# A change to a kernel

A Trainium2 kernel in Tile. Each change is traced through the code before it is run; then its result is given, and at the end why.

## The inputs

From the reference program:

~~~python
D_MODEL = 1024
BATCH = 1
SEQ = 256
DEPTH = 1
CTX_LEN = 256
GRID_W = 64
HEAD_DIM = 64
GQA_HEADS = 8
GQA_KV_HEADS = 2
GQA_GROUP = GQA_HEADS // GQA_KV_HEADS
DIFF_HEADS = 4
DIFF_V_DIM = 2 * HEAD_DIM
MIX_WIDTH = GQA_HEADS * HEAD_DIM + DIFF_HEADS * DIFF_V_DIM
A_Q_COLS = GQA_HEADS * HEAD_DIM
A_KV_COLS = GQA_KV_HEADS * HEAD_DIM
B_QK_COLS = DIFF_HEADS * 2 * HEAD_DIM
B_V_COLS = DIFF_HEADS * DIFF_V_DIM
QKV_COLS = A_Q_COLS + 2 * A_KV_COLS + 2 * B_QK_COLS + B_V_COLS
Q_BLOCK = 128
ROPE_THETA = 10000.0
N_EXPERTS = 32
TOP_K = 4
D_FF = D_MODEL
SWIGLU_ALPHA = 1.702
SWIGLU_LIMIT = 7.0
EXPERT_BLOCK = 128
N_MOD = 6
EPS = 1e-6
DEPTH_2 = 2
N_MIXERS = 2
N_RET = (DEPTH_2 + 1) // 2
N_S5 = DEPTH_2 // 2
RET_HEADS = 4
RET_DK = D_MODEL // RET_HEADS
RET_DV = 2 * RET_DK
RET_QK = RET_HEADS * RET_DK
RET_V = RET_HEADS * RET_DV
RET_PROJ = 2 * RET_QK + 2 * RET_V
RET_CHUNK = 128
ROPE_BASE = 10000.0
S5_GROUP = 16
S5_GROUPS = D_MODEL // S5_GROUP
S5_STATE = 64
def setup_inputs(seed=0):
    out = dict(first_inputs(seed))
    for name, value in second_inputs(seed + 1).items():
        if name != "x":
            out[name + "_2"] = value
    return out
def setup_inputs(seed=0):
    import zlib
    import numpy as np
    out = dict(_drawn_inputs(seed))
    spreads = {}
    factors = {'g_attn': 3.538,
     'gqa_q_norm': 8.0,
     'gqa_k_norm': 8.0,
     'b_router': 3.978,
     'b_in': 8.0,
     'b_out': 8.0,
     's5_lam_re_2': 64.0,
     's5_log_dt_2': 16.211,
     's5_b_re_2': 25.743,
     's5_b_im_2': 24.979,
     's5_c_re_2': 23.706,
     's5_c_im_2': 28.024,
     'ffn_conv_b_2': 5.172,
     'final_norm_g_2': 7.944,
     'diff_subln': 3.825,
     's5_lam_im_2': 5.839}
    for name, (base, spread) in spreads.items():
        noise = np.random.default_rng([zlib.crc32(name.encode()), seed]).standard_normal(out[name].shape)
        drawn = base * np.exp(spread * noise) if base else spread * noise
        out[name] = __import__('jax').numpy.asarray(drawn.astype(out[name].dtype))
    for name, factor in factors.items():
        out[name] = (out[name] * factor).astype(out[name].dtype)
    return out
~~~

## The kernel

This version passes the check below. Parts that the changes do not touch are left out, as marked.

~~~python
from contextlib import ExitStack
import concourse.bass as bass
import concourse.tile as tile
from concourse import mybir
from concourse._compat import with_exitstack
from concourse.masks import make_identity
F32 = mybir.dt.float32
F32R = mybir.dt.float32r
I32 = mybir.dt.int32
U32 = mybir.dt.uint32
ACTF = mybir.ActivationFunctionType
ALU = mybir.AluOpType
AX = mybir.AxisListType
PSUM = bass.MemoryType.PSUM
EPS = 1e-6
NSTAGE = 4
NADA = 2
NMORE = 3
AHEAD = 3
LOW = 500
# ... lines 21 to 28 left out
def bc(ap, dim, n):
    a = list(ap.ap)
    a.insert(dim, [0, n])
    return bass.AP(tensor=ap.tensor, offset=ap.offset, ap=a)
class Ctx:
    pass
class Stream:
    def __init__(self, nc, pool, n, width):
        self.nc, self.pool, self.n, self.width = nc, pool, n, width
        self.sources, self.tiles, self.more = [], {}, None
        self.issued = self.at = 0
        self.held = {}
    def add(self, srcs):
        self.sources += srcs
    def extend(self, pool, n, last):
        self.more = (pool, n, self.issued, last)
    def issue(self, done):
        while self.issued < len(self.sources):
# ... lines 47 to 52 left out
            held.append(i)
# ... lines 54 to 60 left out
    def get(self):
        self.issue(self.at)
        self.at += 1
        return self.tiles.pop(self.at - 1)
class Parts:
    def __init__(self, nc, stream, pool):
        self.nc, self.stream, self.pool = nc, stream, pool
        self.at, self.made, self.ready = 0, {}, 0
    def get(self):
        st = self.stream
        end = 2 * len(st.sources)
        while self.ready < min(self.at + AHEAD + 1, end):
            i, h = divmod(self.ready, 2)
            if h == 0:
                st.issue(i)
                self.raw = st.tiles.pop(i)
            w = self.raw[:, h * 1024:(h + 1) * 1024]
            hi = self.pool.tile([128, 1024], F32R, tag="hi", name="hi")
            lo = self.pool.tile([128, 1024], F32R, tag="lo", name="lo")
            self.nc.scalar.copy(out=hi, in_=w)
            self.nc.vector.tensor_tensor(out=lo, in0=w, in1=hi.bitcast(F32), op=ALU.subtract)
            self.made[self.ready] = (hi, lo)
            self.ready += 1
        st.issue(self.ready // 2)
        self.at += 1
# ... lines 86 to 99 stand in the diff
            for i in cols:
                e.tensor_scalar(out=y[:, i], in0=t[:, i], scalar1=-3.0 * c * c, scalar2=y[:, i], op0=ALU.add, op1=ALU.mult)
        else:
            e.tensor_tensor(out=t, in0=y, in1=y, op=ALU.mult)
            e.tensor_tensor(out=t, in0=t, in1=x, op=ALU.mult)
            e.tensor_scalar(out=t, in0=t, scalar1=-3.0 * c * c, scalar2=None, op0=ALU.add)
            e.tensor_tensor(out=y, in0=y, in1=t, op=ALU.mult)
        c = -2.0 * c ** 3
    e.tensor_scalar(out=y, in0=y, scalar1=1.0 / c, scalar2=None, op0=ALU.mult)
    return y
class Columns:
    def __init__(self, g, cond, out, bias, scales):
        self.g, self.cond, self.out, self.bias, self.scales = g, cond, out, bias, scales
        self.n, self.pool, self.acc = 0, None, None
    def step(self, bank=None):
        g = self.g
        v = g.nc.vector
        blk, h = divmod(self.n % 4, 2)
        if self.n % 4 == 0:
            self.acc = self.pool.tile([128, 1024], F32, tag="acc2", name="acc2")
        dst = self.acc[:, blk * 512:(blk + 1) * 512]
        for k in range(4):
            if k % 2 == 0:
                w = g.wa.get()
            cc = self.cond[:, h * 4 + k:h * 4 + k + 1]
            wk = w[:, k % 2 * 512:(k % 2 + 1) * 512]
            if h == 0 and k == 0:
                v.tensor_scalar(out=dst, in0=wk, scalar1=cc, scalar2=None, op0=ALU.mult)
            else:
                v.scalar_tensor_tensor(out=dst, in0=wk, scalar=cc, in1=dst, op0=ALU.mult, op1=ALU.add)
        self.n += 1
        if self.n % 4 == 0:
            grp = self.n // 4 - 1
            b = bank()
            for m in range(8):
                g.nc.tensor.matmul(out=b[:, m:m + 1], lhsT=self.acc[:, m * 128:(m + 1) * 128], rhs=g.ones[:, :1], start=True, stop=True)
            o = self.out[:, grp * 8:grp * 8 + 8]
            v.tensor_tensor(out=o, in0=b[:, :8], in1=self.bias[:, grp * 8:grp * 8 + 8], op=ALU.add)
            if grp in self.scales:
                v.tensor_scalar(out=o, in0=o, scalar1=1.0, scalar2=None, op0=ALU.add)
def three(pe, o, w, j, a, k, first, last):
    sl = slice(j * 128, (j + 1) * 128)
# ... lines 142 to 148 stand in the diff
            b = bank()
        o = b[:, d % 2 * 256:d % 2 * 256 + 256]
        for k in range(nk):
            if at % 8 == 0:
                w = g.ws.get()
            three(g.nc.tensor, o, w, at % 8, a, k, k == 0, k == nk - 1)
            at += 1
# ... lines 156 to 161 stand in the diff
            g.nc.tensor.matmul(out=o[:, t:t + 1], lhsT=sq[:, k, t * 128:(t + 1) * 128], rhs=g.ones[:, :1], start=(k == 0), stop=(k == n - 1))
def spread(g, pool, r, o):
    d = pool.tile([128, 2, 128], F32, tag="dgs", name="dgs")
    for t in range(2):
        g.nc.vector.tensor_scalar(out=d[:, t], in0=g.ident, scalar1=r[:, t:t + 1], scalar2=None, op0=ALU.mult)
    g.nc.tensor.matmul(out=o, lhsT=g.ones, rhs=d.rearrange("p a b -> p (a b)"), start=True, stop=True)
def attention_block(tc, g):
    nc, A, ws = tc.nc, g.A, g.ws
    v, s, pe = nc.vector, nc.scalar, nc.tensor
    xT1 = g.xT1
    with ExitStack() as es:
        g.wa.pool = es.enter_context(tc.tile_pool(name="wada", bufs=NADA, side="right"))
        s5p = es.enter_context(tc.tile_pool(name="s5p", bufs=1, side="right"))
        ps = es.enter_context(tc.tile_pool(name="ps1", bufs=6, space=PSUM))
        pss = es.enter_context(tc.tile_pool(name="ps1s", bufs=1, space=PSUM))
        sm = es.enter_context(tc.tile_pool(name="sm1", bufs=2))
        c1 = es.enter_context(tc.tile_pool(name="c1", bufs=1))
        def bank(name="b"):
            return ps.tile([128, 512], F32, tag="b", name=name)
        es_h = ExitStack()
        ph = es_h.enter_context(tc.tile_pool(name="ph", bufs=1, side="right"))
        es_x = ExitStack()
        px = es_x.enter_context(tc.tile_pool(name="px", bufs=1, side="right"))
# ... lines 185 to 200 left out
        s.activation(out=e, in_=cv, func=ACTF.Exp, scale=-1.0)
# ... lines 202 to 205 left out
        for b4 in range(4):
            pm = bank("pm")
            for h in range(2):
                w = g.w1.get()
# ... lines 210 to 213 left out
            s.copy(out=row, in_=pm[:2, :])
# ... lines 215 to 217 left out
        mod = c1.tile([128, 16, 2], F32, name="mod")
        v.tensor_tensor(out=mod, in0=pt[:, :32].rearrange("p (m j) -> p m j", j=2),
                        in1=bc(g.pv("b_ada")[:, :16], 2, 2), op=ALU.add)
        v.tensor_scalar(out=mod[:, 8:], in0=mod[:, 8:], scalar1=1.0, scalar2=None, op0=ALU.add)
        v.tensor_tensor(out=mod[:, 8:], in0=mod[:, 8:], in1=bc(g.pv("g_attn"), 2, 2), op=ALU.mult)
        xT = px.tile([128, 8, 512], F32, name="xT")
        ss = c1.tile([128, 4], F32, name="ss")
        toks = [xr[:, 0], xr[:, 1], ct[:, 0], ct[:, 1]]
        for i, t in enumerate(toks):
            s.activation(out=xT[:, 2 * i:2 * i + 2].rearrange("p a b -> p (a b)"), in_=t, func=ACTF.Square, accum_out=ss[:, i:i + 1])
        rs = rsqrt(nc, c1, ss, 4, 1.0 / 1024, "r0")
# ... lines 229 to 231 left out
        for k in range(8):
# ... lines 233 to 235 left out
            s.copy(out=xT[:, k], in_=b)
        for k in range(0, 8, 2):
# ... lines 238 to 240 left out
            s.copy(out=xT1[:, k:k + 2], in_=b.rearrange("p (k t) -> p k t", k=2))
        hh = ph.tile([128, 8, 512], F32R, name="hh")
        hl = ph.tile([128, 8, 512], F32R, name="hl")
        for k in range(8):
            for j in range(2):
                sl = slice(j * 256, (j + 1) * 256)
                s.activation(out=hh[:, k, sl], in_=xT[:, k, sl], func=ACTF.Identity,
                             scale=mod[:, 8 + k, j:j + 1], bias=mod[:, k, j:j + 1])
                v.tensor_scalar(out=xT[:, k, sl], in0=xT[:, k, sl], scalar1=mod[:, 8 + k, j:j + 1],
                                scalar2=mod[:, k, j:j + 1], op0=ALU.mult, op1=ALU.add)
            v.tensor_tensor(out=hl[:, k], in0=xT[:, k], in1=hh[:, k].bitcast(F32), op=ALU.subtract)
        es_x.close()
        g.ada1 = ada = Columns(g, cs[:, 0], g.mod1, g.pv("b_ada")[:, 16:], (2,))
        ada.pool = g.cst
        todo = [16]
        def ada_step(n=1):
            for _ in range(min(n, todo[0])):
                with tc.high_priority(offset=-LOW):
                    ada.step(lambda: pss.tile([128, 512], F32, tag="s", name="pss"))
                todo[0] -= 1
        es_a = es.enter_context(ExitStack())
        pa = es_a.enter_context(tc.tile_pool(name="pa", bufs=1))
        es_t = ExitStack()
        tp = es_t.enter_context(tc.tile_pool(name="tp", bufs=2))
# ... lines 265 to 273 left out
        def rotated(src, out, C, S, nh):
            t1 = tp.tile([128, 512], F32, tag="t1", name="t1", bufs=1)
            t2 = tp.tile([128, 512], F32, tag="t2", name="t2", bufs=1)
            n = nh * 64
            x4 = src.rearrange("p (a h i) -> p a h i", h=2, i=16)
            o4 = t2[:, :n].rearrange("p (a h i) -> p a h i", h=2, i=16)
            S4 = bc(S, 1, nh).rearrange("p n (a h i) -> p n a h i", h=2, i=16)
            v.tensor_tensor(out=t1[:, :n].rearrange("p (n d) -> p n d", d=64),
                            in0=src.rearrange("p (n d) -> p n d", d=64), in1=bc(C, 1, nh), op=ALU.mult)
            for hf in range(2):
                v.tensor_tensor(
                    out=o4[:, :, hf].rearrange("p (n a) i -> p n a i", a=2),
                    in0=x4[:, :, 1 - hf].rearrange("p (n a) i -> p n a i", a=2),
                    in1=S4[:, :, :, hf], op=ALU.mult)
            if out is None:
                out = t1[:, :n]
            v.tensor_tensor(out=out, in0=t1[:, :n], in1=t2[:, :n], op=ALU.add)
            return out
# ... lines 292 to 303 left out
        def project(n, toks):
            bs = {t: bank() for t in toks}
# ... lines 306 to 319 left out
        bs = project(256, (0, 1, 2, 3))
# ... lines 321 to 336 left out
        bs = project(512, (0, 1))
# ... lines 338 to 347 left out
        bs = project(512, (0, 1, 2, 3))
# ... lines 349 to 357 left out
        bs = project(512, (0, 1, 2, 3))
        for t in range(4):
            s.copy(out=vt[:, (t + 2) % 4, 128:], in_=bs[t])
        bs = project(512, (0, 1))
# ... lines 362 to 384 left out
        at = es.enter_context(tc.tile_pool(name="at", bufs=2))
# ... lines 386 to 389 left out
        def soft(b, scale):
            m = at.tile([128, 1], F32, tag="m", name="m")
            v.tensor_reduce(out=m, in_=b, axis=AX.X, op=ALU.max)
            nm = at.tile([128, 1], F32, tag="nm", name="nm")
# ... lines 394 to 471 left out
        with tc.high_priority(offset=-2 * LOW):
# ... lines 473 to 477 left out
        g.ada.pool = g.cst
        for i in range(8):
            with tc.high_priority(offset=-3 * LOW):
                g.ada.step(lambda: pss.tile([128, 512], F32, tag="s", name="pss"))
def router(tc, g, mp, rp, ps):
    nc, A = tc.nc, g.A
    v, s, pe = nc.vector, nc.scalar, nc.tensor
    def bank(name="b"):
        return ps.tile([128, 512], F32, tag="b", name=name)
    hT = rp.tile([128, 8, 256], F32, name="hT")
    sq = rp.tile([128, 8, 256], F32, name="rsq")
    sc = rp.tile([128, 8], F32, name="rsc")
    v.tensor_tensor(out=sc, in0=g.mod1[:, 16:24], in1=g.pv("g_ffn"), op=ALU.mult)
    R = bank()
# ... lines 492 to 502 left out
    g.gate = mp.tile([128, 2, 32], F32, name="gate")
    sel = rp.tile([128, 2, 32], F32, name="sel")
    for t in range(2):
# ... lines 506 to 516 left out
        nm = rp.tile([128, 1], F32, tag=f"nm{t}", name="nm")
# ... lines 518 to 523 left out
        for j in range(4):
            oh = sel[:, t] if j == 0 else rp.tile([128, 32], F32, tag=f"oh{t}", name="oh")
# ... lines 526 to 549 left out
    oh = rp.tile([128, 32], F32, name="coh")
# ... lines 551 to 588 left out
    s.copy(out=gT, in_=b[:32, :256])
# ... lines 590 to 595 left out
def experts(tc, g, mp):
    nc, ws = tc.nc, g.ws
    v, s, pe = nc.vector, nc.scalar, nc.tensor
    NT = 33
    with ExitStack() as es:
# ... lines 601 to 603 left out
        ws.stream.extend(es.enter_context(tc.tile_pool(name="mw", bufs=NMORE)), NMORE, 13 + 33 * 12 - 2)
        ph = es.enter_context(tc.tile_pool(name="pH", bufs=1, space=PSUM))
        pT = es.enter_context(tc.tile_pool(name="pT", bufs=2, space=PSUM))
        py = es.enter_context(tc.tile_pool(name="pY", bufs=2, space=PSUM))
# ... lines 608 to 612 left out
        def gather_sel(e0):
            S = m2.tile([128, 2, 128], F32, tag="S", name="S")
# ... lines 615 to 637 left out
        def up(e, st):
            k, half = divmod(st, 2)
# ... lines 640 to 656 left out
        def bias(e, half):
# ... lines 658 to 660 left out
        def glu(e, what):
            t0, t1 = hT[e, 0], hT.get((e, 1))
# ... lines 663 to 665 left out
                hT[e, 2] = mb.tile([128, 8, 64], F32, tag="sg", name="sg")
# ... lines 667 to 680 left out
                gq[e] = m2.tile([128, 2, 128], F32, tag="gs", name="gs")
# ... lines 682 to 691 left out
        def down(e, k):
            if k == 0:
                yb[e] = [py.tile([128, 512], F32, tag="y", name="yb") for _ in range(2)]
# ... lines 695 to 713 left out
        gb, fb, gq, yb, sb = {}, {}, {}, {}, {}
        gather_sel(0)
        for half in range(2):
# ... lines 717 to 748 left out
def leftovers(tc, g):
    nc, A = tc.nc, g.A
    v, s, pe = nc.vector, nc.scalar, nc.tensor
    with ExitStack() as es:
        lp = es.enter_context(tc.tile_pool(name="lp", bufs=1))
        ps = es.enter_context(tc.tile_pool(name="psl", bufs=4, space=PSUM))
# ... lines 755 to 759 left out
        sg = lp.tile([128, 256], F32, name="lsg")
        oh = lp.tile([128, 32], F32, name="loh")
# ... lines 762 to 828 left out
def angles(tc, g, pool, tp):
# ... lines 830 to 901 left out
    v.tensor_tensor(out=g.fc[:, 1], in0=g.fc[:, 1], in1=tmp, op=ALU.subtract)
    v.tensor_tensor(out=g.fc, in0=g.fc, in1=bc(den, 1, 2), op=ALU.mult)
def s5_powers(tc, g, c, tp):
# ... lines 905 to 910 left out
    for lv in range(6):
        n = 1 << lv
        er, ei = (bc(g.e4[:, lv, j, q0:q0 + 16], 2, n) for j in range(2))
# ... lines 914 to 916 left out
        for o, a, b, op in ((X, x, er, ALU.mult), (t, y, ei, ALU.mult), (X, X, t, ALU.subtract),
                            (Y, x, ei, ALU.mult), (t, y, er, ALU.mult), (Y, Y, t, ALU.add)):
            v.tensor_tensor(out=o, in0=a, in1=b, op=op)
    nc.sync.dma_start(out=g.s5E[c], in_=E)
def s5_parts(tc, g, c, tp, ps):
# ... lines 922 to 931 left out
    fr, fi = (bc(g.fc[:, j, q0:q0 + 4], 2, 16) for j in range(2))
# ... lines 933 to 935 left out
    def powers(u, i0, n, x0, x1, ap, neg):
        ar, ai = (bc(ap[:, :, j, q0:q0 + 4], 3, 16) for j in range(2))
        y0, y1 = bc(x0, 1, n), bc(x1, 1, n)
# ... lines 939 to 941 left out
        tt(u0, u0, t[:, :n], ALU.subtract)
        tt(u1, ar, y1, ALU.mult)
        tt(t[:, :n], ai, y0, ALU.mult)
        if neg:
            u1, tn = (x.rearrange("p n q f -> p (n q f)") for x in (u1, t[:, :n]))
            v.scalar_tensor_tensor(out=u1, in0=u1, scalar=-1.0, in1=tn, op0=ALU.mult, op1=ALU.subtract)
        else:
            tt(u1, u1, t[:, :n], ALU.add)
    R = tp.tile([128, 2, 4, 4, 2, 16], F32, tag="s5R", name="s5R")
    nc.gpsimd.memset(R, 0.0)
# ... lines 952 to 957 left out
    tt(b0, b0, t[:, 0], ALU.subtract)
# ... lines 959 to 962 left out
    with tc.high_priority():
        for j in range(2):
            for h in range(2):
                r = slice(64 * h, 64 * h + 64)
                s.copy(out=R[r, j, :, :, h].rearrange("p q s f -> p s q f"), in_=u[r, j])
    u = tp.tile([128, 2, 4, 4, 16], F32, tag="s5u", name="s5u")
    powers(u, 0, 4, cr, ci, g.ap[:, 1:], True)
    with tc.high_priority():
        for j in range(2):
            for h in range(2):
                r = slice(64 * h, 64 * h + 64)
                ca = CA[j].rearrange("p q (n h f) -> p n q h f", n=5, h=2)[r, :, :, h]
                s.activation(out=ca[:, 0], in_=bcin[r, 2 + j], func=ACTF.Copy, scale=1.0 - 2.0 * j)
                s.copy(out=ca[:, 1:], in_=u[r, j])
        for j in range(2):
            b = ps()
            for q in range(4):
                pe.transpose(out=b[:, q * 128:(q + 1) * 128], in_=R[:, j, q].rearrange("p s h f -> p (s h f)"), identity=g.ident)
            s.copy(out=RT[:, :, j], in_=b.rearrange("p (q m) -> p q m", q=4))
        nc.sync.dma_start(out=g.s5dram[c][:, :2304], in_=o)
        b = ps()
        for q in range(4):
            for j in range(2):
                pe.matmul(out=b[:32, q * 128:(q + 1) * 128], lhsT=R[:, j, q, 3].rearrange("p h f -> p (h f)"), rhs=CA[j][:, q, :128],
                          start=(j == 0), stop=(j == 1))
        K = tp.tile([32, 4, 4, 32], F32, tag="s5K", name="s5K")
        s.copy(out=K, in_=b[:32].rearrange("p (q n m) -> p q n m", q=4, n=4))
        dd = tp.tile([32, 4, 32], F32, tag="s5d", name="s5d")
        tt(dd, bc(g.ident[:32, :32], 1, 4), bc(g.s5d[:, q0:q0 + 4], 2, 32), ALU.mult)
        tt(K[:, :, 0], K[:, :, 0], dd, ALU.add)
        for st in range(4):
            s.copy(out=T[32 * st:32 * st + 32, :, 32 * st:128], in_=K[:, :, :4 - st].rearrange("p q n m -> p q (n m)"))
        nc.sync.dma_start(out=g.s5dram[c][:, 2304:], in_=T.rearrange("p q n -> p (q n)"))
def second_block(tc, g, out):
    nc, A, ws, ada = tc.nc, g.A, g.ws, g.ada
    v, s, pe = nc.vector, nc.scalar, nc.tensor
# ... lines 999 to 1030 stand in the diff
            pe.transpose(out=b[:, j * 128:(j + 1) * 128], in_=g.yacc[:, j % 2, (k + j // 2) * 128:(k + j // 2 + 1) * 128], identity=g.ident)
        for j in range(2):
            x = xT[:, k + j]
# ... lines 1034 to 1061 stand in the diff
            w = ws.get()
            for t in range(2):
                tsl = slice(t * 128, (t + 1) * 128)
                for k in range(2):
                    kk = 2 * u + k
                    for i, (x, y) in enumerate(((a[0], w[0]), (a[0], w[1]), (a[1], w[0]))):
# ... lines 1068 to 1083 stand in the diff
                s.activation(out=cv, in_=gt, func=ACTF.Identity, scale=cw[:, 44 + i:45 + i], bias=g.pv("conv_b")[:, l * 22 + i:l * 22 + i + 1])
                v.scalar_tensor_tensor(out=cv[:, 1:], in0=gt[:, :255], scalar=cw[:, 22 + i:23 + i], in1=cv[:, 1:], op0=ALU.mult, op1=ALU.add)
                v.scalar_tensor_tensor(out=cv[:, 2:], in0=gt[:, :254], scalar=cw[:, i:i + 1], in1=cv[:, 2:], op0=ALU.mult, op1=ALU.add)
                sg = f2.tile([128, 256], F32, tag="sg", name="sg")
                s.activation(out=sg, in_=cv, func=ACTF.Sigmoid)
                v.tensor_tensor(out=cv, in0=b[:, :256], in1=cv, op=ALU.mult)
                v.tensor_tensor(out=cv, in0=cv, in1=sg, op=ALU.mult)
# ... lines 1091 to 1123 stand in the diff
                              start=(c == 0), stop=(c == 1))
            v.tensor_tensor(out=sd[:, 0], in0=b[:, :256], in1=dec[:, h], op=ALU.mult)
            v.tensor_tensor(out=sd[:, 1, 128:], in0=b[:, 256:384], in1=dec[:, h, :128], op=ALU.mult)
            st = r2.tile([128, 2, 6], F32, tag="st", name="st")
# ... lines 1128 to 1184 stand in the diff
        uT = p5.tile([128, 8, 256], F32, name="uT")
        U = p5.tile([128, 32, 64], F32, name="U")
        M = p5.tile([128, 2, 4, 64], F32, name="M")
        v.memset(M, 0.0)
        U4 = U.rearrange("p (c q) j -> p q c j", q=4)
        u4 = uT.rearrange("p c (j s) -> p s c j", s=4)
        y4 = tm.tile([128, 8, 256], F32, tag="sq", name="y4", bufs=1).rearrange("p a (q j) -> p (a q) j", j=64)
# ... lines 1192 to 1198 stand in the diff
                s.copy(out=uT[:, d:d + 2], in_=b.rearrange("p (a t) -> p a t", a=2))
        def shuffle(half):
            cs = slice(4 * half, 4 * half + 4)
            for qq in range(4):
                for st in range(4):
                    (s.copy if (qq + st) % 2 else v.tensor_copy)(out=U4[32 * st:32 * st + 32, qq, cs], in_=u4[32 * qq:32 * qq + 32, st, cs])
        def outputs(half):
            cs = slice(4 * half, 4 * half + 4)
            for qq in range(4):
                for st in range(4):
                    (s.copy if (qq + st) % 2 else v.tensor_copy)(out=u4[32 * qq:32 * qq + 32, st, cs], in_=yv[32 * st:32 * st + 32, qq, cs])
            for h in range(2):
                sl = slice(4 * half + 2 * h, 4 * half + 2 * h + 2)
                s.copy(out=hh[:, sl], in_=uT[:, sl])
                v.tensor_tensor(out=hl[:, sl], in0=uT[:, sl], in1=hh[:, sl].bitcast(F32), op=ALU.subtract)
        def core5(c):
            o = q5.tile([128, S5W], F32, tag="s5i", name="s5i")
            nc.sync.dma_start(out=o, in_=g.s5dram[c])
            E = q5.tile([128, 2, 4, 64], F32, tag="s5e", name="s5e")
            nc.sync.dma_start(out=E, in_=g.s5E[c // 4][:, :, c % 4 * 4:c % 4 * 4 + 4])
            RT = o[:, 0:1024].rearrange("p (q i m) -> p q i m", q=4, i=2)
            CA = [o[:, 1024 + 640 * i:1664 + 640 * i].rearrange("p (q n) -> p q n", q=4) for i in range(2)]
            T = o[:, 2304:2816].rearrange("p (q n) -> p q n", q=4)
            Ec, Es = (E[:, i].rearrange("p q j -> p (q j)") for i in range(2))
# ... lines 1223 to 1229 stand in the diff
            b3 = b.rearrange("p (i x) -> p i x", i=2)
            t1 = q5.tile([128, 2, 256], F32, tag="t1", name="t1")
            t2 = q5.tile([128, 2, 256], F32, tag="t2", name="t2")
            v.tensor_tensor(out=t1, in0=b3, in1=bc(Ec, 1, 2), op=ALU.mult)
            v.tensor_tensor(out=t2, in0=b3, in1=bc(Es, 1, 2), op=ALU.mult)
            z = q5.tile([128, 2, 256], F32, tag="z", name="z", bufs=1)
            v.tensor_tensor(out=t1[:, 0], in0=t1[:, 0], in1=t2[:, 1], op=ALU.add)
            v.tensor_tensor(out=t1[:, 1], in0=t1[:, 1], in1=t2[:, 0], op=ALU.subtract)
            for i in range(2):
                v.tensor_tensor_scan(out=z[:, i], data0=m, data1=t1[:, i], initial=0.0, op0=ALU.mult, op1=ALU.add)
            v.tensor_tensor(out=t1, in0=z, in1=bc(Ec, 1, 2), op=ALU.mult)
            v.tensor_tensor(out=t2, in0=z, in1=bc(Es, 1, 2), op=ALU.mult)
            S = q5.tile([128, 2, 4, 64], F32, tag="S", name="S")
            nc.gpsimd.memset(S[:, :, :, 0:1], 0.0)
            t1q, t2q = (t.rearrange("p i (q j) -> p i q j", q=4)[:, :, :, :63] for t in (t1, t2))
# ... lines 1245 to 1251 stand in the diff
                for i in range(2):
# ... lines 1253 to 1259 stand in the diff
                s.activation(out=t, in_=t, func=ACTF.Sigmoid, scale=2.0 * 0.7978845608028654)
                v.tensor_tensor(out=yf, in0=yb[0], in1=t, op=ALU.mult)
        inputs(0)
# ... lines 1263 to 1267 left out
        for c in range(2, 4):
            core5(c)
        outputs(0)
# ... lines 1271 to 1301 stand in the diff
                pe.transpose(out=b[:, k * 128:(k + 1) * 128], in_=xT[:, 4 * h + k, t * 128:(t + 1) * 128], identity=g.ident)
            v.scalar_tensor_tensor(out=o[:, h * 512:(h + 1) * 512], in0=b, scalar=r[:, t:t + 1], in1=gf[:, h * 512:(h + 1) * 512], op0=ALU.mult, op1=ALU.mult)
        nc.sync.dma_start(out=out[t * 128:(t + 1) * 128, :], in_=o)
    es.close()
@with_exitstack
def tile_body(ctx, tc, A, out, dbg=None, stop=3):
    nc = tc.nc
    g = Ctx()
    g.A, g.dbg, g.nc = A, dbg, nc
# ... lines 1311 to 1315 left out
    g.ws, g.w1, g.wa = Parts(nc, st, wsp), Stream(nc, wst, NSTAGE, 2048), Stream(nc, None, NADA, 1024)
# ... lines 1317 to 1334 left out
        st.add([rw[j] for j in (h, 4 + h, 8 + 2 * h, 9 + 2 * h, 16 + 2 * h, 17 + 2 * h)])
# ... lines 1336 to 1342 left out
    def dump(nm, t):
        nc.sync.dma_start(out=dbg[nm], in_=t)
    g.dump = dump
# ... lines 1346 to 1354 left out
    es_x = g.es_x = ExitStack()
# ... lines 1356 to 1364 left out
    if stop >= 3:
        g.c2 = cst.tile([128, 8], F32, name="c2")
        e = cst.tile([128, 8], F32, name="c2e")
        nc.scalar.activation(out=e, in_=g.pv("c_2"), func=ACTF.Exp, scale=-1.0)
# ... lines 1369 to 1374 left out
        g.ada = Columns(g, g.c2, mod2, g.pv("ada_b"), (1, 4, 7, 10))
# ... lines 1376 to 1380 left out
    with ExitStack() as es:
        mp = es.enter_context(tc.tile_pool(name="mp", bufs=1))
# ... lines 1383 to 1391 left out
        with ExitStack() as er:
            rp = er.enter_context(tc.tile_pool(name="rp", bufs=1))
            ps = er.enter_context(tc.tile_pool(name="ps2", bufs=4, space=PSUM))
            g.bout = rp.tile([32, 1024], F32, name="bout")
            nc.scalar.dma_start(out=g.bout, in_=A["b_out"])
            router(tc, g, mp, rp, ps)
            if dbg:
                dump("gate", g.gate)
                dump("rk", g.rk)
# ... lines 1401 to 1410 left out
def host_arrays(inputs):
# ... lines 1412 to 1420 left out
    I = {k: np.asarray(a) for k, a in inputs.items()}
# ... lines 1422 to 1448 left out
    bs = [I[f"s5_{n}_2"][0].reshape(8, 4, 2, 64, 16).transpose(0, 2, 3, 1, 4).reshape(8, 128, 4, 16) for n in ("b_re", "b_im")]
# ... lines 1450 to 1469 left out
    dec = np.where(df >= 0, np.exp(lg[:, None, None] * np.maximum(df, 0)), 0.0) / 16.0
# ... lines 1471 to 1477 left out
    C = np.stack([c, c], axis=2).reshape(2, 128, 64)
    S = np.stack([-s, s], axis=2).reshape(2, 128, 64)
# ... lines 1480 to 1485 left out
    for nm, a in parts:
# ... lines 1487 to 1490 left out
def kernel(**inputs):
# ... lines 1492 to 1496 left out
    A = {k[3:-5]: nc.dram_tensor(k, a.shape, mybir.dt.from_np(a.dtype), kind="ExternalInput").ap() for k, a in arrays.items()}
# ... lines 1498 to 1502 left out
~~~

## The check

Each version is built for the chip and then run in the instruction-level simulator with its race detector on. The run must end, and the outputs must be finite and agree with the reference within bounds. A version can fail by a data race, a semaphore race, a deadlock, NaN or inf, wrong values, a read of memory that it has not written, or a refusal by the build. The simulator fills memory that was never written with NaN and refuses most reads of bytes that still belong to an earlier tile. Tile gives a tile its slot at its first write; tiles of one tag take their slots in the order in which the code first writes them, while other ready work may be reordered; a deadlock over slots is found when the kernel is built.

## Change 1, to the kernel above

~~~diff
--- before.py
+++ after.py
@@ -86,14 +86,15 @@
         return self.made.pop(self.at - 1)
 def rsqrt(nc, pool, ss, n, scale, tag, e=None):
     v, e = nc.vector, e or nc.gpsimd
-    x = pool.tile([128, n], F32, tag=tag + "x", name="rsx")
+    x = ss if scale is None else pool.tile([128, n], F32, tag=tag + "x", name="rsx")
     y = pool.tile([128, n], F32, tag=tag + "y", name="rsy")
     t = pool.tile([128, n], F32, tag=tag + "t", name="rst")
-    v.tensor_scalar(out=x, in0=ss, scalar1=scale, scalar2=EPS, op0=ALU.mult, op1=ALU.add)
+    if scale is not None:
+        v.tensor_scalar(out=x, in0=ss, scalar1=scale, scalar2=EPS, op0=ALU.mult, op1=ALU.add)
     v.tensor_scalar(out=y.bitcast(I32), in0=x.bitcast(I32), scalar1=-0.5, scalar2=float(0x5F3759DF), op0=ALU.mult, op1=ALU.add)
     c = 1.0
     for _ in range(3):
-        if n <= 2:
+        if n <= 4:
             cols = [slice(i, i + 1) for i in range(n)]
             for i in cols:
                 e.tensor_scalar(out=t[:, i], in0=y[:, i], scalar1=y[:, i], scalar2=x[:, i], op0=ALU.mult, op1=ALU.mult)
@@ -142,7 +143,7 @@
     pe.matmul(out=o, lhsT=w[0][:, sl], rhs=a[0][:, k], start=first, stop=False)
     pe.matmul(out=o, lhsT=w[0][:, sl], rhs=a[1][:, k], start=False, stop=False)
     pe.matmul(out=o, lhsT=w[1][:, sl], rhs=a[0][:, k], start=False, stop=last)
-def residual(g, bank, xT, nk, a, gate, sq=None):
+def residual(g, bank, xT, nk, a, gate, sq=None, then=None):
     at, w = 0, None
     for d in range(8):
         if d % 2 == 0:
@@ -156,6 +157,8 @@
         g.nc.vector.scalar_tensor_tensor(out=xT[:, d], in0=o, scalar=gate[:, d:d + 1], in1=xT[:, d], op0=ALU.mult, op1=ALU.add)
         if sq is not None:
             g.nc.scalar.activation(out=sq[:, d], in_=xT[:, d], func=ACTF.Square)
+        if then is not None:
+            then(d)
 def column_sums(g, o, sq, n=8):
     for t in range(2):
         for k in range(n):
@@ -999,32 +1002,78 @@
     es = ExitStack()
     b2 = es.enter_context(tc.tile_pool(name="b2", bufs=1))
     tm = es.enter_context(tc.tile_pool(name="tm", bufs=2))
-    ps = es.enter_context(tc.tile_pool(name="ps3", bufs=8, space=PSUM))
+    psb = es.enter_context(tc.tile_pool(name="ps3", bufs=4, space=PSUM))
+    psc = es.enter_context(tc.tile_pool(name="ps3c", bufs=3, space=PSUM))
+    pss = es.enter_context(tc.tile_pool(name="ps3s", bufs=1, space=PSUM))
     def bank(name="b"):
-        return ps.tile([128, 512], F32, tag="b", name=name)
+        return psb.tile([128, 512], F32, tag="b", name=name)
+    def core_bank(name="c"):
+        return psc.tile([128, 512], F32, tag="c", name=name)
+    def small_bank(name="s"):
+        return pss.tile([128, 512], F32, tag="s", name=name)
+    def ada_step():
+        with tc.high_priority(offset=-LOW):
+            ada.step(small_bank)
     xT = g.xT1
     g.wa = g.wa2
     g.wa.pool = es.enter_context(tc.tile_pool(name="wada2", bufs=NADA))
     hh = b2.tile([128, 8, 256], F32R, name="h2h")
     hl = b2.tile([128, 8, 256], F32R, name="h2l")
-    def squares():
+    def squares(tag="sq"):
         return tm.tile([128, 8, 256], F32, tag="sq", name="sq", bufs=1)
+    def spread_to(r, tag="R"):
+        b = small_bank()
+        spread(g, tm, r, b[:, :256])
+        R = tm.tile([128, 256], F32, tag=tag, name="R", bufs=1)
+        s.copy(out=R, in_=b[:, :256])
+        return R
     def inverse(sq, tag="n"):
-        b = bank()
+        b = small_bank()
         column_sums(g, b, sq)
-        return rsqrt(nc, tm, b[:, :2], 2, 1.0 / 1024, tag)
-    def modulated(r, sc, sh):
-        R = bank()
-        spread(g, tm, r, R[:, :256])
+        return rsqrt(nc, tm, b[:, :2], 2, 1.0 / 1024, tag, v)
+    def modulated(R, sc, sh):
         for k in range(8):
-            y = tm.tile([128, 256], F32, tag="mody", name="mody", bufs=3)
-            v.scalar_tensor_tensor(out=y, in0=xT[:, k], scalar=sc[:, k:k + 1], in1=R[:, :256], op0=ALU.mult, op1=ALU.mult)
+            y = tm.tile([128, 256], F32, tag="mody", name="mody", bufs=2)
+            v.scalar_tensor_tensor(out=y, in0=xT[:, k], scalar=sc[:, k:k + 1], in1=R, op0=ALU.mult, op1=ALU.mult)
             s.activation(out=hh[:, k], in_=y, func=ACTF.Identity, bias=sh[:, k:k + 1])
             v.scalar_tensor_tensor(out=hl[:, k], in0=y, scalar=sh[:, k:k + 1], in1=hh[:, k].bitcast(F32), op0=ALU.add, op1=ALU.subtract)
+    class Early:
+        def __init__(self, sc, sh):
+            self.es = ExitStack()
+            pool = self.es.enter_context(tc.tile_pool(name="early", bufs=1, side="right"))
+            self.sc = sc
+            self.h = pool.tile([128, 8, 258], F32R, name="eh")
+            self.l = pool.tile([128, 8, 258], F32R, name="el")
+            c = (slice(None), slice(None), slice(256, 258))
+            s.copy(out=self.h[c], in_=bc(sh, 2, 2))
+            v.tensor_tensor(out=self.l[c], in0=bc(sh, 2, 2), in1=self.h[c].bitcast(F32), op=ALU.subtract)
+        def put(self, k):
+            sck = self.sc[:, k:k + 1]
+            s.activation(out=self.h[:, k, :256], in_=xT[:, k], func=ACTF.Copy, scale=sck)
+            v.scalar_tensor_tensor(out=self.l[:, k, :256], in0=xT[:, k], scalar=sck, in1=self.h[:, k, :256].bitcast(F32),
+                                   op0=ALU.mult, op1=ALU.subtract)
+        def products(self):
+            self.b = []
+            for i in range(4):
+                b = bank()
+                chunks8(b[:, :258], (self.h, self.l))
+                self.b.append(b)
+            self.es.close()
+        def out(self, i, R, o):
+            b = self.b[i]
+            t = tm.tile([128, 1], F32, tag="ecol", name="ecol", bufs=4)
+            s.copy(out=t, in_=b[:, 256:257])
+            v.tensor_tensor(out=o, in0=b[:, :256], in1=R, op=ALU.mult)
+            s.activation(out=o, in_=o, func=ACTF.Identity, bias=t)
+    def chunks8(o, a):
+        w = ws.get()
+        for k in range(8):
+            three(pe, o, w, k, a, k, k == 0, k == 7)
     mod = ada.out[:, :48]
     gf = g.pv("g_final")
     es_s = ExitStack()
     sq, sq2 = squares(), es_s.enter_context(tc.tile_pool(name="sq2", bufs=1)).tile([128, 8, 256], F32, name="sq2")
+    early = Early(mod[:, 8:16], mod[:, 0:8])
     for k in range(0, 8, 2):
         b = bank()
         for j in range(4):
@@ -1034,28 +1083,25 @@
             v.scalar_tensor_tensor(out=x, in0=b[:, j * 256:(j + 1) * 256], scalar=g.mod1[:, 24 + k + j:25 + k + j], in1=x, op0=ALU.mult, op1=ALU.add)
             s.activation(out=sq[:, k + j], in_=x, func=ACTF.Square)
             s.activation(out=x, in_=x, func=ACTF.Copy, scale=gf[:, k + j:k + j + 1])
+            early.put(k + j)
             s.activation(out=sq2[:, k + j], in_=x, func=ACTF.Square)
-    r1 = inverse(sq, "f")
-    b = bank()
-    column_sums(g, b, sq2)
+    b = small_bank()
+    column_sums(g, b, sq)
+    column_sums(g, b[:, 2:4], sq2)
+    q = tm.tile([128, 4], F32, tag="r1q", name="r1q")
+    v.tensor_scalar(out=q[:, 0:2], in0=b[:, 0:2], scalar1=1.0 / 1024, scalar2=EPS, op0=ALU.mult, op1=ALU.add)
+    v.tensor_scalar(out=q[:, 2:4], in0=q[:, 0:2], scalar1=EPS, scalar2=None, op0=ALU.mult)
+    v.scalar_tensor_tensor(out=q[:, 2:4], in0=b[:, 2:4], scalar=1.0 / 1024, in1=q[:, 2:4], op0=ALU.mult, op1=ALU.add)
     es_s.close()
-    q = tm.tile([128, 2], F32, tag="r1q", name="r1q")
-    v.tensor_tensor(out=q, in0=r1, in1=r1, op=ALU.mult)
-    v.tensor_tensor(out=q, in0=b[:, :2], in1=q, op=ALU.mult)
-    r2 = rsqrt(nc, tm, q, 2, 1.0 / 1024, "n")
-    v.tensor_tensor(out=r2, in0=r1, in1=r2, op=ALU.mult)
-    modulated(r2, mod[:, 8:16], mod[:, 0:8])
-    R = bank()
-    spread(g, tm, r1, R[:, :256])
-    for k in range(8):
-        v.tensor_tensor(out=xT[:, k], in0=R[:, :256], in1=xT[:, k], op=ALU.mult)
+    r = rsqrt(nc, tm, q, 4, None, "f", v)
+    early.products()
+    R = spread_to(r[:, 2:4])
+    modulated(R, mod[:, 8:16], mod[:, 0:8])
+    R1 = spread_to(r[:, 0:2], "R1")
+    with tc.high_priority(offset=-LOW):
+        for k in range(8):
+            v.tensor_tensor(out=xT[:, k], in0=R1, in1=xT[:, k], op=ALU.mult)
     g.es_x.close()
-    if g.dbg:
-        g.dump("x2T", xT)
-    def chunks8(o, a):
-        w = ws.get()
-        for k in range(8):
-            three(pe, o, w, k, a, k, k == 0, k == 7)
     def by_token(a):
         bs = [bank() for _ in range(2)]
         for u in range(4):
@@ -1068,16 +1114,30 @@
                         pe.matmul(out=bs[t], lhsT=x[:, kk, tsl], rhs=y[:, k * 512:(k + 1) * 512],
                                   start=(kk == 0 and i == 0), stop=(kk == 7 and i == 2))
         return bs
-    def ffn(l, mod, between):
+    def next_norm(sc, sh):
+        early, sq = Early(sc, sh), squares()
+        return early, sq
+    def normed(early, sq, sc, sh):
+        r = inverse(sq)
+        early.products()
+        R = spread_to(r)
+        modulated(R, sc, sh)
+        return R
+    def ffn(l, mod, early, R, between, last):
         with ExitStack() as ef:
             fp = ef.enter_context(tc.tile_pool(name=f"ffn{l}", bufs=1))
             f2 = ef.enter_context(tc.tile_pool(name=f"ffn{l}t", bufs=2))
             ah = fp.tile([128, 22, 256], F32R, name="ah")
             al = fp.tile([128, 22, 256], F32R, name="al")
             for i in range(22):
-                b = bank()
-                chunks8(b[:, :256], (hh, hl))
-                chunks8(b[:, 256:], (hh, hl))
+                if i < 2:
+                    b = f2.tile([128, 512], F32, tag="eo", name="eo")
+                    early.out(2 * i + 1, R, b[:, 256:])
+                    early.out(2 * i, R, b[:, :256])
+                else:
+                    b = bank()
+                    chunks8(b[:, :256], (hh, hl))
+                    chunks8(b[:, 256:], (hh, hl))
                 cw = g.pv("conv_w")[:, l * 66:(l + 1) * 66]
                 gt = b[:, 256:]
                 cv = f2.tile([128, 256], F32, tag="cv", name="cv")
@@ -1091,33 +1151,43 @@
                 s.copy(out=ah[:, i], in_=cv)
                 v.tensor_tensor(out=al[:, i], in0=cv, in1=ah[:, i].bitcast(F32), op=ALU.subtract)
                 between(i)
-            sq = squares()
-            residual(g, bank, xT, 22, (ah, al), mod[:, 40:48], sq)
-        return sq
+            return last((ah, al))
     with ExitStack() as er:
         rp = er.enter_context(tc.tile_pool(name="ret", bufs=1))
-        r2 = er.enter_context(tc.tile_pool(name="ret2", bufs=2))
-        dec = rp.tile([128, 4, 256], F32, name="dec")
+        es_r = ExitStack()
+        r2 = es_r.enter_context(tc.tile_pool(name="ret2", bufs=1))
+        dec = r2.tile([128, 4, 256], F32, name="dec")
         nc.scalar.dma_start(out=dec, in_=A["cst_decay"])
         oh = rp.tile([128, 16, 256], F32R, name="oh")
         ol = rp.tile([128, 16, 256], F32R, name="ol")
-        kept = {}
-        def rotated(nm):
-            b = bank()
-            chunks8(b[:, :256], (hh, hl))
-            chunks8(b[:, 256:], (hh, hl))
+        def rotated(nm, first=None):
+            if first is None:
+                b = bank()
+                chunks8(b[:, :256], (hh, hl))
+                chunks8(b[:, 256:], (hh, hl))
+            else:
+                b = r2.tile([128, 512], F32, tag="eo" + nm, name="eo")
+                for a in range(2):
+                    early.out(first + a, R, b[:, a * 256:(a + 1) * 256])
             b3 = b.rearrange("p (a t) -> p a t", a=2)
             t1 = o = r2.tile([128, 2, 256], F32, tag=nm, name=nm)
-            t2 = r2.tile([128, 2, 256], F32, tag="t2", name="t2", bufs=1)
+            t2 = r2.tile([128, 2, 256], F32, tag="t2", name="t2")
             v.tensor_tensor(out=t1, in0=b3, in1=bc(g.rcos, 1, 2), op=ALU.mult)
             v.tensor_tensor(out=t2, in0=b3, in1=bc(g.rsin, 1, 2), op=ALU.mult)
             v.tensor_tensor(out=o[:, 0], in0=t1[:, 0], in1=t2[:, 1], op=ALU.subtract)
             v.tensor_tensor(out=o[:, 1], in0=t2[:, 0], in1=t1[:, 1], op=ALU.add)
             return o
-        def core(h):
-            q, k, vs, gs = kept.pop(h)
-            sd = r2.tile([128, 2, 256], F32, tag="sd", name="sd", bufs=1)
-            b = bank()
+        for h in range(4):
+            q = rotated("q", 0 if h == 0 else None)
+            k = rotated("k", 2 if h == 0 else None)
+            ada_step()
+            vs = r2.tile([128, 2, 512], F32, tag="vs", name="vs")
+            bs = by_token((hh, hl))
+            for t in range(2):
+                s.copy(out=vs[:, t], in_=bs[t])
+            ada_step()
+            sd = r2.tile([128, 2, 256], F32, tag="sd", name="sd")
+            b = core_bank()
             for m in range(2):
                 for c in range(2):
                     pe.matmul(out=b[:, m * 256:m * 256 + 256 - m * 128], lhsT=k[:, c, m * 128:(m + 1) * 128], rhs=q[:, c, m * 128:],
@@ -1128,57 +1198,48 @@
             mv = r2.tile([128, 2, 2], F32, tag="mv", name="mv")
             ob = []
             for t in range(2):
-                o = bank()
+                o = core_bank()
                 ob.append(o)
                 for m in range(t + 1):
                     pe.matmul(out=o, lhsT=sd[:, m, t * 128:(t + 1) * 128], rhs=vs[:, m], start=(m == 0), stop=(m == t))
                 v.bn_stats(out=st[:, t], in_=o)
                 v.bn_aggr(out=mv[:, t], in_=st[:, t])
-            r = rsqrt(nc, r2, mv[:, :, 1], 2, 1.0, "g")
+            r = rsqrt(nc, r2, mv[:, :, 1], 2, 1.0, "g", v)
+            gs = r2.tile([128, 2, 512], F32, tag="gs", name="gs")
+            bs = by_token((hh, hl))
             for t in range(2):
-                y = r2.tile([128, 512], F32, tag="y", name="y", bufs=1)
+                s.activation(out=gs[:, t], in_=bs[t], func=ACTF.Sigmoid)
+                v.tensor_tensor(out=gs[:, t], in0=bs[t], in1=gs[:, t], op=ALU.mult)
+            for t in range(2):
+                y = r2.tile([128, 512], F32, tag="y", name="y", bufs=2)
                 v.tensor_scalar(out=y, in0=ob[t], scalar1=mv[:, t, 0:1], scalar2=r[:, t:t + 1], op0=ALU.subtract, op1=ALU.mult)
                 v.tensor_tensor(out=y, in0=y, in1=gs[:, t], op=ALU.mult)
-                b = bank()
+                b = core_bank()
                 for j in range(4):
                     pe.transpose(out=b[:, j * 128:(j + 1) * 128], in_=y[:, j * 128:(j + 1) * 128], identity=g.ident)
                 b3 = b.rearrange("p (j n) -> p j n", j=4)
                 d = (slice(None), slice(4 * h, 4 * h + 4), slice(t * 128, (t + 1) * 128))
                 s.copy(out=oh[d], in_=b3)
                 v.tensor_tensor(out=ol[d], in0=b3, in1=oh[d].bitcast(F32), op=ALU.subtract)
-        for h in range(4):
-            q = rotated("q")
-            k = rotated("k")
-            ada.step(bank)
-            vs = r2.tile([128, 2, 512], F32, tag="vs", name="vs")
-            bs = by_token((hh, hl))
-            for t in range(2):
-                s.copy(out=vs[:, t], in_=bs[t])
-            ada.step(bank)
-            if h >= 1:
-                core(h - 1)
-            gs = r2.tile([128, 2, 512], F32, tag="gs", name="gs", bufs=1)
-            bs = by_token((hh, hl))
-            for t in range(2):
-                s.activation(out=gs[:, t], in_=bs[t], func=ACTF.Sigmoid)
-                v.tensor_tensor(out=gs[:, t], in0=bs[t], in1=gs[:, t], op=ALU.mult)
-            kept[h] = (q, k, vs, gs)
-            ada.step(bank)
-            ada.step(bank)
-        core(3)
-        sq = squares()
-        residual(g, bank, xT, 16, (oh, ol), mod[:, 16:24], sq)
-    if g.dbg:
-        g.dump("x3T", xT)
+            ada_step()
+            ada_step()
+        es_r.close()
+        sc, sh = mod[:, 32:40], mod[:, 24:32]
+        early, sq = next_norm(sc, sh)
+        residual(g, bank, xT, 16, (oh, ol), mod[:, 16:24], sq, early.put)
+    R = normed(early, sq, sc, sh)
     def between0(i):
         if i < 16 and i % 2 == 0:
-            ada.step(bank)
-    modulated(inverse(sq), mod[:, 32:40], mod[:, 24:32])
-    sq = ffn(0, mod, between0)
-    if g.dbg:
-        g.dump("x4T", xT)
+            ada_step()
+    gate = mod[:, 40:48]
     mod = ada.out[:, 48:]
-    modulated(inverse(sq), mod[:, 8:16], mod[:, 0:8])
+    sc, sh = mod[:, 8:16], mod[:, 0:8]
+    def last0(a):
+        early, sq = next_norm(sc, sh)
+        residual(g, bank, xT, 22, a, gate, sq, early.put)
+        return early, sq
+    early, sq = ffn(0, mod, early, R, between0, last0)
+    R = normed(early, sq, sc, sh)
     with ExitStack() as e5:
         p5 = e5.enter_context(tc.tile_pool(name="s5m", bufs=1))
         q5 = e5.enter_context(tc.tile_pool(name="s5t", bufs=2))
@@ -1192,7 +1253,11 @@
         yv = y4.rearrange("p (c q) j -> p q c j", q=4)
         yb = {}
         def inputs(half):
-            for d in range(4 * half, 4 * half + 4, 2):
+            if half == 0:
+                for d in range(4):
+                    early.out(d, R, uT[:, d])
+                return
+            for d in range(4, 8, 2):
                 b = bank()
                 chunks8(b[:, :256], (hh, hl))
                 chunks8(b[:, 256:], (hh, hl))
@@ -1223,7 +1288,7 @@
             m = M[:, c % 2]
             s.copy(out=m[:, :, 1:], in_=bc(g.m4[:, 4 * c:4 * c + 4], 2, 63))
             m = m.rearrange("p q j -> p (q j)")
-            b = bank()
+            b = core_bank()
             for q in range(4):
                 for i in range(2):
                     pe.matmul(out=b[:, i * 256 + q * 64:i * 256 + q * 64 + 64], lhsT=RT[:, q, i], rhs=U[:, 4 * c + q], start=True, stop=True)
@@ -1245,7 +1310,7 @@
             v.tensor_tensor(out=S[:, 0, :, 1:], in0=t1q[:, 0], in1=t2q[:, 1], op=ALU.subtract)
             v.tensor_tensor(out=S[:, 1, :, 1:], in0=t2q[:, 0], in1=t1q[:, 1], op=ALU.add)
             if c % 2 == 0:
-                yb[0] = bank()
+                yb[0] = core_bank()
             for q in range(4):
                 yo = yb[0][:, (c % 2 * 4 + q) * 64:(c % 2 * 4 + q) * 64 + 64]
                 pe.matmul(out=yo, lhsT=T[:, q], rhs=U[:, 4 * c + q], start=True, stop=False)
@@ -1253,7 +1318,7 @@
                     pe.matmul(out=yo, lhsT=CA[i][:, q, 32:], rhs=S[:, i, q], start=False, stop=(i == 1))
             if c % 2 == 1:
                 yf = y4[:, 8 * (c // 2):8 * (c // 2) + 8].rearrange("p q j -> p (q j)")
-                t = q5.tile([128, 512], F32, tag="g1", name="g1", bufs=1)
+                t = q5.tile([128, 512], F32, tag="t2", name="g1")
                 s.activation(out=t, in_=yb[0], func=ACTF.Square)
                 v.tensor_scalar(out=t, in0=t, scalar1=0.044715, scalar2=1.0, op0=ALU.mult, op1=ALU.add)
                 v.tensor_tensor(out=t, in0=yb[0], in1=t, op=ALU.mult)
@@ -1271,31 +1336,33 @@
         for c in range(4, 8):
             core5(c)
         outputs(1)
-        if g.dbg:
-            g.dump("gelu", uT)
         for i in range(8):
-            ada.step(bank)
-        sq = squares()
+            ada_step()
+        sc, sh = mod[:, 32:40], mod[:, 24:32]
+        early, sq = next_norm(sc, sh)
         for d in range(8):
             b = bank()
             chunks8(b[:, :256], (hh, hl))
             chunks8(b[:, 256:], (hh, hl))
-            sg = q5.tile([128, 256], F32, tag="sg", name="sg")
+            sg = q5.tile([128, 2, 256], F32, tag="t1", name="sg")[:, 0]
             s.activation(out=sg, in_=b[:, 256:], func=ACTF.Sigmoid)
             v.tensor_tensor(out=sg, in0=b[:, :256], in1=sg, op=ALU.mult)
             v.scalar_tensor_tensor(out=xT[:, d], in0=sg, scalar=mod[:, 16 + d:17 + d], in1=xT[:, d], op0=ALU.mult, op1=ALU.add)
             s.activation(out=sq[:, d], in_=xT[:, d], func=ACTF.Square)
-            ada.step(bank)
-    if g.dbg:
-        g.dump("x5T", xT)
-    modulated(inverse(sq), mod[:, 32:40], mod[:, 24:32])
-    gfp = es.enter_context(tc.tile_pool(name="gfp", bufs=1, side="right"))
+            early.put(d)
+            ada_step()
+    R = normed(early, sq, sc, sh)
+    gfp = es.enter_context(tc.tile_pool(name="gfp", bufs=1))
     gf = gfp.tile([128, 1024], F32, name="gf")
     nc.scalar.dma_start(out=gf, in_=A["final_g"].partition_broadcast(128))
-    sq = ffn(1, mod, lambda i: None)
-    r = inverse(sq, "z")
+    def last1(a):
+        sq = squares()
+        residual(g, bank, xT, 22, a, mod[:, 40:48], sq)
+        return sq
+    sq = ffn(1, mod, early, R, lambda i: None, last1)
+    r = inverse(sq)
     for t in range(2):
-        o = tm.tile([128, 1024], F32, tag="fo", name="fo")
+        o = gfp.tile([128, 1024], F32, tag="fo", name="fo", bufs=2)
         for h in range(2):
             b = bank()
             for k in range(4):
~~~

### Trace

1. Hunks, in order.
- `rsqrt`: `scale=None` makes `x` the input itself; the per-column path covers `n <= 4`.
- `residual`: new callback `then(d)` after each `xT[:, d]` update.
- PSUM: `ps3` (8) becomes tags `b` (4), `c` (3), `s` (1). New: `ada_step`, `spread_to` (SBUF tags `R`, `R1`), class `Early` (right-side pool, `eh`, `el` of [128, 8, 258]); `mody` drops to 2 buffers.
- First norm: both sums in one small bank, `q` of [128, 4], one `rsqrt`.
- `ffn`: chunks 0 and 1 come from `early.out`; the residual moves into `last`.
- Retention: `ret2` with `bufs=1`, `core` inlined on tag `c`.
- S5: `inputs(0)` uses `early.out`; `g1` joins tag `t2`, `sg` joins `t1`; `early.put(d)` enters the gate loop.
- Tail: `gfp` moves to the left side and holds `fo`.

2. `rsqrt`. With `scale=None`, `x` is `q`, only read, and all four columns are written by the three vector lines above the call. For `n = 4` the column form gives `t = y*y*x`, then `y = (t - 3c²)*y`, the same values as the wide form. The call `rsqrt(nc, c1, ss, 4, ...)` takes this path on GpSimd with SBUF operands only, which is legal.

3. First norm arithmetic. Old factor: `r1 * rsqrt(r1² * m2 + EPS)`, which equals `1/sqrt(m2 + EPS/r1²)` with `1/r1² = m1 + EPS`. New: `q[:, 0:2] = m1 + EPS`, `q[:, 2:4] = m2 + EPS * q[:, 0:2]`. They agree. Do four groups in one bank spoil each other? `column_sums` runs `k = 0..7` for column 0, then columns 1, 2, 3. The Trainium skill, "PSUM — Partial Sum Buffer", states that a first matmul clears the bank's bits and not its data, and that matmuls complete in program order. Each group ends before the next starts, so the sums survive.

4. `Early` arithmetic. Columns 0..255 hold `x * sc`, columns 256..257 hold `sh`. The product gives `W·(x*sc)` and `W·sh`; `out` forms `b[:, :256] * R + b[:, 256]`. `R` depends on the token only, so this equals `W·(x*sc*R + sh)`. 258 fp32 are 1032 bytes, inside one 2 KiB bank. `out` has one PSUM input per vector instruction. The later `xT = R1 * xT` follows `put` and `modulated` in code, and Tile orders that write after those reads.

5. Weight order. `products` makes four `ws.get()` calls. They replace q, q, k, k of head 0; chunks 0 and 1 of each `ffn` (parts `2i` to `b[:, :256]`, `2i+1` to `b[:, 256:]`); and `uT[:, 0..3]` in S5. Each head still draws q, k, v, g. The sequence of parts is unchanged.

6. PSUM slots. 4 + 3 + 1 = 8 banks. Can `products` hold all of tag `b` while something it depends on needs one? Release needs `R`; `inverse` and `spread_to` use tag `s`, whose tiles are freed by the first `rsqrt` line or by `s.copy(out=R, ...)`. The next `bank()` in code comes after the four `out` calls in all four uses. Tag `c` in a head: scores, `ob[0]`, `ob[1]` fill three slots; the transpose of `t = 0` takes the scores slot, freed once `sd` is written; that of `t = 1` takes the slot of `ob[0]`, freed by `y`. In `core5`, `yb[0]` spans two calls beside two `b` tiles: three at most. No cycle forms.

7. SBUF tags and pools. `t2` has two slots: `t2` of core `c` is last read by the `S` lines, and `g1` has the same 2048 bytes. `sq` (`bufs=1`) is first written in the gate loop, after `outputs(1)` has read `y4`. Tag `R` is rewritten only after the previous `early.out` calls in code. `early` adds 2 × 8 × 258 × 4 = 16512 bytes per partition; `mody`, `g1`, `sg` and `fo` shrink or move. Lines that size the other pools are left out, so no total can be formed.

8. Who writes `ada.out`, and when? `Columns.step` writes `self.out[:, grp * 8:grp * 8 + 8]` only when `self.n % 4 == 0`, with `grp = self.n // 4 - 1`. Printed steps: 8 in `attention_block`, 16 in retention, 8 in `between0`, 8 before the gate loop, 8 inside it. The sum is 48, twelve groups, 96 columns, which matches two halves of 48 and the scale groups `(1, 4, 7, 10)`. Group `g` is written at step `4(g+1)`.

9. Each `Early` against that count.
- First: `n = 8`; reads columns 0:8 and 8:16, groups 0 and 1, written.
- After retention: `n = 24`; `sh` group 3, `sc` group 4, gate group 2, written.
- `last0`: `n = 32`; `gate` was bound to columns 40:48 (group 5) before `mod` was rebound; `sh` 48:56 and `sc` 56:64 are groups 6 and 7, written at steps 28 and 32 (`i = 6`, `i = 14`).
- S5: `n = 40` at `next_norm`; `sh = mod[:, 24:32]` is columns 72:80, group 9, written at step 40. `sc = mod[:, 32:40]` is columns 80:88, group 10, written at step 44.

10. The gate loop by hand. The body ends `early.put(d)` then `ada_step()`.
- `d = 0`: `put` reads column 80 with `n = 40`; the step makes 41.
- `d = 1`, `d = 2`: columns 81, 82 at `n = 41`, `42`.
- `d = 3`: column 83 at `n = 43`; the step makes 44 and writes 80:88.
- `d = 4..7`: columns 84..87, written; step 48 writes group 11.
The old code read these columns in `modulated` after the loop. Now four reads precede the write in code, so Tile places the write after them on every schedule; this is no race and no wait cycle. The lines that allocate `mod2` are left out; no printed line writes columns 80:84 earlier.

11. Following the value. `scale=sck` in `s.activation(out=self.h[:, k, :256], ...)` and `scalar=sck` in the vector line take never-written bytes, which the simulator fills with NaN. `eh` and `el` are NaN for `k = 0..3`. `products` contracts over all `k`, so all four banks are NaN in columns 0..255. `ffn(1)` chunks 0 and 1 carry it into `ah`, `al`; `last1` contracts over 22 chunks into every `xT[:, d]`, then `o`, then `out`.

12. Tail. `gate` for `last1` is group 11, written at step 48, before `ffn(1)`. `fo` has two slots for two trips, and `inverse` reuses tag `n` in a pool of two buffers. These add no fault.

13. Weighing. The early read of columns 80..83 is certain on every schedule. A refusal for space would come first but no printed line supports it. A refused read would need those bytes to belong to an earlier tile, which the printed lines do not show; the first 80 columns of the same tile have been written by then. The forecast is that the build succeeds and NaN appears in `eh` at `d = 0` of the S5 gate loop and reaches the output.

Verdict before the run: it produces NaN or inf (chance of passing: 4 in 100).

### Result

The version read memory that it had not written, or went out of bounds.

~~~text
RuntimeError: Attempt to read data for sbuf tensor mod2_77 (id: 12) accessed memory that's uninitialized
~~~

## Trying a fix

Steps 9 to 11 found this fault. The message's `mod2` is what `ada.out` views; 77 and 12 look like its serial and id, not columns. The read is `early.put(d)` for d = 0 to 3, so `sc` needs step 44 before the gate loop.

~~~diff
--- before.py
+++ after.py
@@ -1337,5 +1337,5 @@
             core5(c)
         outputs(1)
-        for i in range(8):
+        for i in range(12):
             ada_step()
         sc, sh = mod[:, 32:40], mod[:, 24:32]
@@ -1351,5 +1351,6 @@
             s.activation(out=sq[:, d], in_=xT[:, d], func=ACTF.Square)
             early.put(d)
-            ada_step()
+            if d % 2 == 1:
+                ada_step()
     R = normed(early, sq, sc, sh)
     gfp = es.enter_context(tc.tile_pool(name="gfp", bufs=1))
~~~

Twelve steps take the count from 32 to 44, so group 10 is written before the first `put`. Four steps at odd `d` end at 48, so group 11 still precedes `ffn(1)` and the weight stream keeps its length and order. No tile is added. The remaining risk is a fault in `ffn(1)` or the tail, which the failed run may not have reached; every other printed `Early` reads written groups, so it weighs little. Chance of passing: 88 in 100.

The patched version passed the check.

The run confirms that counting 44 steps before the first `put` is enough, and that `ffn(1)` and the tail hold no further fault that the check finds; the patched version was not run on a chip. The patch cures the fault and keeps `early.put(d)` in the loop. It gives up four of the eight steps that stood among the gate products. The two hunks were tested only together.

## Why change 1 failed

The deciding rule is in the code: `Columns.step` writes its eight columns only when `self.n % 4 == 0`, so a group is complete only at its fourth step. Before the change, `modulated` read these columns after the loop, at step 48, which kept every read behind the write.

A chip would be harmed too (not run): by the code, four scale columns would be stale SBUF bytes that feed the chunks 0 and 1 products of `ffn(1)`.

The trace in hindsight. The forecast of failure and its cause were right; the manner was not. Step 10 decided it, and its counts hold: columns 80..83 are read after 40 to 43 steps and written at step 44.

Step 13 is false in "A refused read would need those bytes to belong to an earlier tile": the message refuses a read of uninitialized memory. Step 11 is false in "`eh` and `el` are NaN for `k = 0..3`" and in the spread to `out` that it draws from this: the run stopped at the read. The last sentence of step 13, that NaN appears in `eh` and reaches the output, is false for the same reason.

Step 10 rested on the left-out allocation of `mod2`, and step 8 on printed steps only; the message confirms unwritten bytes in that tile, and the patched version, which moves only steps, passed. Step 7's space doubt and step 6's slot question are settled: the build succeeded.

To carry over. When a read of a table that is filled in counted steps moves from after a loop into it, count the steps issued before each trip's read and compare with the step that writes the columns that this trip reads.
